# A change to a kernel

A Trainium2 kernel in raw Bass. Each change is traced through the code before it is run; then its result is given, and at the end why.

## The inputs

From the reference program:

~~~python
D_MODEL = 1024
BATCH = 1
SEQ = 512
DEPTH = 1
DEC_BATCH = 8
DEC_SEQ = 1
PAST_LEN = 4096
PAGE_SIZE = 128
MIX_WIDTH = D_MODEL
POOL_WIDTH = MIX_WIDTH // 2
POOL_GROUPS = 4
POOL_GROUP_DIM = POOL_WIDTH // POOL_GROUPS
POOL_WINDOWS = (2, 4, 8, 16)
POOL_BUF = max(POOL_WINDOWS) - 1
MLSTM_WIDTH = MIX_WIDTH - POOL_WIDTH
MLSTM_HEADS = 4
MLSTM_HEAD_DIM = MLSTM_WIDTH // MLSTM_HEADS
MLSTM_CHUNK = 64
N_MEM = 256
CA_HEADS = 4
CA_HEAD_DIM = D_MODEL // CA_HEADS
N_GROUPS = 4
EXPERTS_PER_GROUP = 4
N_EXPERTS = N_GROUPS * EXPERTS_PER_GROUP
TOP_K = 2
D_EXPERT = D_MODEL // 4
ALPHA = (2 * DEPTH) ** 0.25
BETA = (8 * DEPTH) ** -0.25
LN_EPS = 1e-5
GATE_OFF = POOL_WIDTH + 4 * MLSTM_WIDTH
IN_COLS = GATE_OFF + 2 * MLSTM_HEADS
kernel_name = "hymba_pool_mlstm_memxattn_hmoe_step"
F32 = jnp.float32
~~~

The reference program's inputs, by name, type and shape:

~~~text
x_prompt: float32 [1, 512, 1024]
x_sample: float32 [8, 1, 1024]
mem_prompt: float32 [1, 256, 1024]
cache_pool: float32 [1, 8, 15, 512]
state_mlstm_C: float32 [1, 8, 4, 128, 128]
state_mlstm_n: float32 [1, 8, 4, 128]
state_mlstm_m: float32 [1, 8, 4]
cache_mem_k: float32 [1, 8, 256, 4, 256]
cache_mem_v: float32 [1, 8, 256, 4, 256]
emb_ln_g: float32 [1024]
emb_ln_b: float32 [1024]
w_in: float32 [1, 1024, 2568]
b_i: float32 [1, 4]
b_f: float32 [1, 4]
pool_w: float32 [1, 4, 128, 128]
pool_scale: float32 [1, 512]
mlstm_norm_g: float32 [1, 512]
w_out: float32 [1, 1024, 1024]
ln1_g: float32 [1, 1024]
ln1_b: float32 [1, 1024]
ca_wq: float32 [1, 1024, 1024]
ca_wk: float32 [1, 1024, 1024]
ca_wv: float32 [1, 1024, 1024]
ca_wo: float32 [1, 1024, 1024]
ln2_g: float32 [1, 1024]
ln2_b: float32 [1, 1024]
w_gr: float32 [1, 1024, 4]
b_gr: float32 [1, 4]
w_er: float32 [1, 1024, 16]
b_er: float32 [1, 16]
w_gate: float32 [1, 16, 1024, 256]
w_up: float32 [1, 16, 1024, 256]
w_down: float32 [1, 16, 256, 1024]
ln3_g: float32 [1, 1024]
ln3_b: float32 [1, 1024]
~~~

## The kernel

This version passes the check below. Parts that the changes do not touch are left out, as marked.

~~~python
import numpy as np
import concourse.bass as bass
from concourse import mybir
from contextlib import ExitStack
F32 = mybir.dt.float32
BF16 = mybir.dt.bfloat16
U32 = mybir.dt.uint32
I32 = mybir.dt.int32
ALU = mybir.AluOpType
ACT = mybir.ActivationFunctionType
AX = mybir.AxisListType.X
D = 1024
NP_, NS = 512, 8
NTOK = NP_ + NS
TR = 128
# ... lines 16 to 18 left out
PROMPT = [0, 1, 2, 4]
NQT = len(PROMPT)
LAST_NORM = [3, 0, 1, 2, 4]
KC = D // 128
H, HD = 4, 128
PW = 512
NPOOL = 15
# ... lines 26 to 32 left out
WR = 3
# ... lines 34 to 60 left out
GRP = [(0, 312), (312, 208)]
# ... lines 62 to 65 left out
PADC = 16
# ... lines 67 to 102 left out
def layer_kernel(nc, a, o):
    (o_xp, o_xs, o_ppool, o_pC, o_pn, o_pm, o_pmk, o_pmv, o_spool, o_sC, o_sn, o_sm) = o
    ctx = ExitStack()
    with ctx:
        def sb(name, shape, dt=F32):
            return ctx.enter_context(nc.sbuf_tensor(name, shape, dt))
        def sem(name):
            return ctx.enter_context(nc.semaphore(name))
# ... lines 111 to 123 left out
        wring = sb("wring", [128, WR, KC, 512])
# ... lines 125 to 144 left out
        P = sb("P", [128, 21038])
# ... lines 146 to 150 left out
        ident = con[:, 0:128]
# ... lines 152 to 156 left out
        uT = view(0, 4 * uw, "p (g c) -> p g c", g=4)
# ... lines 158 to 172 left out
        mixT = view(16878, 4160, "p (k c) -> p k c", k=KC)
        memn = view(16878, 2048, "p (m d) -> p m d", m=2)
# ... lines 175 to 226 left out
        gu_slots += [xT.rearrange("p k c -> p (k c)")[:, 0:2 * KC * DE], view(16878, 2 * KC * DE)]
        CHOICE_SLOT = 1
        loads_of = lambda t: 16 if t in (0, 1) else 32
        second_choice = gu_slots[CHOICE_SLOT].rearrange("p (t d) -> p t d", t=NQT)
        gu = [x.rearrange("p (g k f) -> p g k f", g=2, k=KC) for x in gu_slots]
        dn = [view(2 * D * n, 2 * D, "p (f d) -> p f d", f=2) for n in range(WR)]
        dn += [mkT.rearrange("p k m -> p (k m)").rearrange("p (f d) -> p f d", f=2), mv[:, :, :]]
        cache = smp[0:NS * NPOOL, 0:512]
        un = smp[:, 0:512]
        qsn, ksn, vsn, n0 = [smp[0:NS, 512 * i:512 * (i + 1)] for i in range(1, 5)]
        qs2 = smp[0:NS, 0:D]
        ctxs = smp[:, 2048:2304]
        cross_rows = smp[0:NS, 1120:1120 + D]
# ... lines 240 to 262 left out
        chosen = smp[0:1, 2462:2462 + NSORT].bitcast(I32)
        eps = sb("eps", [128, 1])
        act_full, act_free, dve_full, dve_free = sem("act_full"), sem("act_free"), sem("dve_full"), sem("dve_free")
# ... lines 266 to 272 stand in the diff
        x3_centred, x3_scaled, last_ready, x_out, half_out = [sem(s) for s in ("x3_centred", "x3_scaled", "last_ready", "x_out", "half_out")]
        var_ready, rstd_ready = sem("var_ready"), sem("rstd_ready")
        out_done, beta_out = sem("out_done"), sem("beta_out")
# ... lines 276 to 323 left out
        at, used = {}, {}
        def wcols(w, c0, n=512):
            return w[0].rearrange("(k p) c -> p k c", p=128)[:, :, c0:c0 + n]
        BLOCKS = [("wk0", wcols(a["ca_wk"], 0)), ("wk1", wcols(a["ca_wk"], 512)),
# ... lines 328 to 334 left out
        BI = {name: i for i, (name, _) in enumerate(BLOCKS)}
# ... lines 336 to 377 left out
        def add_windows(add, g, link):
            src = uT[:, g]
            for j in range(g + 1):
                d, s = pp[:, j % 2], 1 << j
                ins = add(d[:, PADC:PADC + NP_], src[:, PADC:PADC + NP_], src[:, PADC - s:PADC + NP_ - s], ALU.add)
# ... lines 383 to 387 left out
        def _(pe):
            na, nd = [0], [0]
            def bank_a():
                k = na[0]
                na[0] += 1
# ... lines 393 to 395 left out
            def bank_d():
                k = nd[0]
                nd[0] += 1
                if k >= 3:
                    pe.wait_ge(dve_free, k - 2)
                return RING_D[k % 3]
            mm = nc.tensor.matmul
            def use_block(name):
                i = BI[name]
                pe.wait_ge(blk_in[i % WR], 16 * (i // WR + 1))
                return wring[:, i % WR]
            def contract(out, lhs, rhs, n=KC):
                for k in range(n):
                    last = mm(out, lhs(k), rhs(k), start=(k == 0), stop=(k == n - 1))
                return last
            def project(name, cts, src=xT, groups=GRP):
                w = use_block(name)
                for ct in cts:
                    for c0, cn in groups:
                        bk = bank_a()
                        last = contract(bk[:, 0:cn], lambda k: w[:, k, ct * 128:ct * 128 + 128],
# ... lines 417 to 426 stand in the diff
            def memory_block(name, m, between=None):
                w = wring[:, 0] if name == "wk0" else use_block(name)
                bk = bank_a()
                for k in range(KC):
                    if k == 5 and between:
                        between()
                    if name == "wk0" and m == 0 and k % 2 == 0:
                        if k < 6:
                            pe.wait_ge(wk_in[k // 2], 16)
                        else:
                            use_block(name)
                    last = mm(bk[:, :], memT[:, k, m * 128:m * 128 + 128], w[:, k, :], start=(k == 0), stop=(k == KC - 1))
                last.then_inc(act_full, 1)
                used[BI[name]] = (act_full, na[0])
                at["memory", name, m] = na[0]
            def transpose_cache():
                pe.wait_ge(cache_in, 16)
                bk = bank_d()
                n = NS * NPOOL
                for g in range(4):
                    last = nc.tensor.transpose(bk[:, g * n:g * n + n], cache[:, g * 128:g * 128 + 128], ident[0:n, 0:n])
                last.then_inc(dve_full, 1)
            def transpose_keys(m):
                pe.wait_ge(act_free, at["memory", "wk1", m])
                for q in range(2):
                    bk = bank_a()
                    for k in range(4):
                        last = nc.tensor.transpose(bk[:, k * 128:k * 128 + 128], mkn[:, m, (4 * q + k) * 128:(4 * q + k + 1) * 128], ident)
                    last.then_inc(act_full, 1)
            def transpose_x(t, ready, nth=None):
                pe.wait_ge(ready, t + 1 if nth is None else nth + 1)
                n = rows_of(t)
                for q in range(2):
                    bk = bank_a()
                    for k in range(4):
                        last = nc.tensor.transpose(bk[:, k * n:k * n + n], xn[0:n, t, (4 * q + k) * 128:(4 * q + k + 1) * 128], ident[0:n, 0:n])
                    last.then_inc(act_full, 1)
                at["x2 rows", t] = na[0]
            turn_memory(0, (bank_a(), bank_d()))
            second = (bank_a(), bank_d())
# ... lines 467 to 482 left out
            memory_block("wv1", 1)
            transpose_cache()
            transpose_x(4, x0_ready)
# ... lines 486 to 492 stand in the diff
                    for g in range(4):
                        k = 2 * g + j
                        last = mm(bk[32 * g:32 * g + 32, 0:cn], wg[:, 8 * k:8 * k + 32], xT[:, k, c0:c0 + cn], start=(j == 0), stop=(j == 1))
                last.then_inc(act_full, 1)
            gate_parts = na[0]
            def product(name, p, halves=(0, 1)):
                w, x = factors(name)[p]
                n = parts_width(name, p)
                if p == 1:
                    use_block(name)
# ... lines 503 to 511 left out
                for i in halves:
# ... lines 513 to 515 left out
                    bank = part_bank(name, p, i)
                    for k in range(4):
                        if name in ROWS:
                            last = mm(bank[:, 0:n], x[:, k, 128 * i:128 * i + 128], w[:, k, :], start=(k == 0), stop=(k == 3))
                        else:
                            last = mm(bank[:, 0:n], w[:, k, 128 * i:128 * i + 128], x[:, k, :], start=(k == 0), stop=(k == 3))
                    last.then_inc(part_full, 1)
                used[BI[name]] = (part_full, made[name, 4, 1] + 1)
            pe.wait_ge(dve_free, nd[0])
            product("q", 1)
            pe.wait_ge(act_free, gate_parts)
            for c0, cn in GRP:
                bk = bank_a()
                mm(bk[0:36, 0:cn], con[:, 340:376], parts[:, c0:c0 + cn], start=True, stop=True).then_inc(act_full, 1)
# ... lines 530 to 551 left out
            nc.tensor.transpose(bk[0:NS, 44:48], frow[:, NP_:NTOK], ident[0:4, 0:4]).then_inc(dve_full, 1)
            at["gcol"] = nd[0]
            for src in (qT, kT):
# ... lines 555 to 557 left out
                last.then_inc(dve_full, 1)
            pe.wait_ge(act_free, sample_values)
            bk = bank_d()
            for h in range(H):
                last = nc.tensor.transpose(bk[:, h * NS:h * NS + NS], vsn[:, h * 128:h * 128 + 128], ident[0:NS, 0:NS])
            last.then_inc(dve_full, 1)
            offs = [0]
            for t in range(NQT):
                offs.append(offs[-1] + NP_ - t * TR)
            def scores(h):
                for t in range(NQT):
                    bk = bank_d()
                    mm(bk[:, 0:NP_ - t * TR], kT[:, h, t * TR:t * TR + TR], qT[:, h, t * TR:NP_], start=True, stop=True).then_inc(dve_full, 1)
                    at["scores", h, t] = nd[0]
                bk = bank_d()
                for t in range(NQT):
                    last = nc.tensor.transpose(bk[:, t * 128:t * 128 + 128], kT[:, h, t * TR:t * TR + TR], ident)
                last.then_inc(dve_full, 1)
                at["keys", h] = nd[0]
            def numerators(h):
                for j in range(NQT):
                    pe.wait_ge(sel_done, NQT * h + j + 1)
                    bk = bank_a()
                    for i in range(j + 1):
                        c0 = offs[i] + (j - i) * TR
                        last = mm(bk[:, 0:HD + 1], pst[:, c0:c0 + TR], vn[:, i, h, :], start=(i == 0), stop=(i == j))
                    last.then_inc(act_full, 1)
                at["numerators", h] = na[0]
            def state(h):
                pe.wait_ge(dve_free, at["keys", h])
                bk = bank_d()
                for i in range(NQT):
                    last = mm(bk[:, 0:HD + 1], kw[:, i, :], vn[:, i, h, :], start=(i == 0), stop=(i == NQT - 1))
                last.then_inc(dve_full, 1)
                at["state", h] = nd[0]
            def transpose_heads(h, bk=None):
                pe.wait_ge(hn_ready, h + 1)
                bk = bk or bank_d()
                for t in range(NQT):
                    last = nc.tensor.transpose(bk[:, t * TR:t * TR + TR], hn[:, h % 2, t, 0:HD], ident)
# ... lines 598 to 604 stand in the diff
                last.then_inc(dve_full, 1)
                at["last u", i] = nd[0]
# ... lines 607 to 643 stand in the diff
                for h in range(H):
                    last = nc.tensor.transpose(bk[:, h * HD:h * HD + HD], stateT[:, h, :], ident)
                last.then_inc(act_full, 1)
                at["states"] = na[0]
            def rows_project(t, names, src, between=None):
                for name in names:
                    w = use_block(name)
                    bk = bank_d()
                    for k in range(KC):
                        if k == KC // 2 and between:
                            between()
                        last = mm(bk[:, :], src[:, k, START[t]:START[t] + TR], w[:, k, :], start=(k == 0), stop=(k == KC - 1))
                    last.then_inc(dve_full, 1)
                    used[BI[name]] = (dve_full, nd[0])
            def rows_samples(names, src):
                ws = [use_block(name) for name in names]
                bk = bank_a()
                for k in range(KC):
                    for g in range(4):
                        last = mm(bk[32 * g:32 * g + NS, 0:256], src[:, k, NP_:NTOK], ws[g // 2][:, k, g % 2 * 256:g % 2 * 256 + 256],
# ... lines 664 to 687 stand in the diff
            bk = bank_d()
            for h in range(H):
                last = nc.tensor.transpose(bk[0:NS, h * 128:h * 128 + 128], cq[:, h, :], ident)
            last.then_inc(dve_full, 1)
            rows_project(2, WO, mixT)
            transpose_x(1, x1_ready)
            pe.wait_ge(samples_dve, HEADS_READY)
            bk = bank_d()
            for h in range(H):
                last = nc.tensor.transpose(bk[:, h * NS:h * NS + NS], vsn[:, h * 128:h * 128 + 128], ident[0:NS, 0:NS])
            last.then_inc(dve_full, 1)
            samples_mixed = nd[0]
            rows_project(4, WO, mixT)
            transpose_x(2, x1_ready)
            pe.wait_ge(dve_free, samples_mixed)
            rows_samples(WO, mixT)
            for name in WO:
                used[BI[name]] = (act_full, na[0])
            pe.wait_ge(act_free, at["x2 rows", 2])
            pe.wait_ge(dve_free, nd[0])
            product("wq0", 1)
            transpose_x(4, x1_ready, 3)
            at["x1 prompt"] = na[0]
# ... lines 711 to 713 left out
            at["x1 turned"] = na[0]
# ... lines 715 to 720 left out
            for q in range(2):
                bk = bank_a()
                for k in range(4):
                    last = nc.tensor.transpose(bk[0:NS, k * 128:k * 128 + 128], qcT[:, 4 * q + k, NP_:NTOK], ident)
# ... lines 725 to 736 left out
            def transpose_probs(n):
# ... lines 738 to 741 left out
                last.then_inc(dve_full, 1)
# ... lines 743 to 766 left out
            def transpose_sample_scores():
# ... lines 768 to 771 left out
                last.then_inc(dve_full, 1)
                at["sample scores"] = nd[0]
            def transpose_sample_probs():
# ... lines 775 to 778 left out
                last.then_inc(dve_full, 1)
# ... lines 780 to 807 left out
            def router_rows(t, bk=None):
# ... lines 809 to 811 left out
                mm(bk[0:n, 0:20], lgT[:, t % 2, 0:n], con[:, 376:396], start=True, stop=True).then_inc(dve_full, 1)
                at.setdefault(("router rows", t), nd[0])
            def count_choices(n):
# ... lines 815 to 818 left out
                last.then_inc(dve_full, 1)
# ... lines 820 to 828 left out
            def count_last():
# ... lines 830 to 835 left out
                last.then_inc(dve_full, 1)
            def pick_tokens():
# ... lines 838 to 843 left out
                last.then_inc(dve_full, 1)
# ... lines 845 to 855 left out
            def spare():
                pe.wait_ge(act_free, na[0] - 2)
# ... lines 858 to 897 left out
            pe.wait_ge(act_free, na[0])
# ... lines 899 to 906 left out
            pe.wait_ge(act_free, na[0])
# ... lines 908 to 921 left out
            pe.wait_ge(dve_free, nd[0])
            pe.wait_ge(act_free, na[0])
# ... lines 924 to 1005 left out
            with pe.If(over > 0):
                with pe.Fori(0, NE) as e:
                    pe.wait_ge(ov_w, e * 48 + 48)
                    for c in range(NCH):
                        n = e * NCH + c
                        pe.wait_ge(ov_x, n * 16 + 16)
                        for q in range(2):
                            for j in range(4):
                                kk = 4 * q + j
                                last = nc.tensor.transpose(ps[q][:, j * C:j * C + C], xg[:, 0, kk * 128:kk * 128 + 128], ident)
# ... lines 1016 to 1020 left out
                        for f in range(2):
                            last = nc.tensor.transpose(HT[0][:, f * C:f * C + C], hrow[:, 0, f * 128:f * 128 + 128], ident)
                        last.then_inc(ov_pe, 1)
                        pe.wait_ge(ov_dve, n * 4 + HIDDEN_COPIED)
                        for q in range(2):
                            for f in range(2):
                                last = mm(YB[q][:, :], hT[:, 0, f, :], dn[0][:, f, q * 512:q * 512 + 512], start=(f == 0), stop=(f == 1))
                        last.then_inc(ov_pe, 1)
        @block.sync
        def _(sp):
            def block_load(i):
                if i >= WR:
                    sp.wait_ge(*used[i - WR])
                sp.dma_start(wring[:, i % WR], BLOCKS[i][1]).then_inc(blk_in[i % WR], 16)
# ... lines 1035 to 1042 left out
                s = n % WS
                sp.dma_start(gu[s][:, 0], one_expert(gate_w, e)).then_inc(gu_in[s], 16)
                sp.dma_start(gu[s][:, 1], one_expert(up_w, e)).then_inc(gu_in[s], 16)
            def down_load(e, n):
# ... lines 1047 to 1053 stand in the diff
            block_load(1)
            xp = a["x_prompt"][0]
            for t in PROMPT:
                sp.dma_start(xn[:, t, :], xp[START[t]:START[t] + TR, :]).then_inc(x_in, 16)
            sp.dma_start(xn[0:NS, SAMPLES, :], a["x_sample"][:, 0, :]).then_inc(x_in, 16)
# ... lines 1059 to 1061 left out
            sp.dma_start(cache, a["cache_pool"][0].rearrange("b r c -> (b r) c")).then_inc(cache_in, 16)
            for i in range(3, BI["wc0"] + 1):
# ... lines 1064 to 1072 left out
            block_load(BI["wc1"])
# ... lines 1074 to 1081 left out
            sp.wait_ge(*used[NB - WR])
# ... lines 1083 to 1088 left out
            for n in range(1, NFULL):
                sp.wait_ge(*used[NB - WR + n])
# ... lines 1091 to 1121 left out
            with sp.If(over > 0):
                sp.wait_ge(x_out, 16)
                sp.wait_ge(half_out, 16)
                sp.wait_ge(rows_out, 16 * NQT)
# ... lines 1126 to 1145 left out
                for t in range(NT):
                    n = rows_of(t)
                    sp.dma_start(centred3[0:n, t, :], x2_d[START[t]:START[t] + n, :]).then_inc(x_in, 16)
                for i, t in enumerate(LAST_NORM):
# ... lines 1150 to 1156 left out
            sp.wait_ge(rows_out, 16 * NQT)
# ... lines 1158 to 1166 left out
        def _(act):
# ... lines 1168 to 1172 left out
                nf[0] += 1
                act.wait_ge(act_full, k + 1)
                return RING_A[k % 3]
            def link(ins):
# ... lines 1177 to 1183 stand in the diff
            act.dma_start(con[:, 128:COLS], a["consts"][:, 128:COLS]).then_inc(con_in, 16)
            def take_memory(name, hf, m):
                dstn = mkn if name == "k" else mv
                bk = full()
# ... lines 1188 to 1225 left out
            act.wait_ge(small_in, 16 * 13)
# ... lines 1227 to 1236 left out
            A(trow[:, 0:NP_], trow[:, 0:NP_], ACT.Exp, scale=-1.0).then_inc(rows_act, 1)
# ... lines 1238 to 1243 left out
            for t in range(NQT):
                offs.append(offs[-1] + NP_ - t * TR)
            def take_projection(dstn, cts, scale, groups=GRP, off=0):
                for ct in cts:
                    for c0, cn in groups:
                        bk = full()
                        A(dstn[:, ct, off + c0:off + c0 + cn], bk[:, 0:cn], ACT.Copy, scale=scale).then_inc(act_free, 1)
            def weights(h):
# ... lines 1252 to 1254 left out
                for t in range(NQT):
                    bias = gcol[:, 4 * t + h:4 * t + h + 1]
                    A(wcol[:, t, h:h + 1], mb[:, NP_ - 1:NP_], ACT.Exp, bias=bias)
                    ins = A(pst[:, offs[t]:offs[t + 1]], mb[:, t * TR:NP_], ACT.Exp, bias=bias)
                    ins.then_inc(wexp_done, 1)
            def take_numerators(h):
                if h >= 2:
                    act.wait_ge(dve_full, at["heads", h - 2])
                for j in range(NQT):
                    bk = full()
                    A(hn[:, h % 2, j, :], bk[:, 0:HD + 1], ACT.Copy).then_inc(act_free, 1)
            def take_og(cts):
                for ct in cts:
                    for c0, cn in GRP:
                        bk = full()
                        A(sgT[:, ct, c0:c0 + cn], bk[:, 0:cn], ACT.Exp, scale=-1.0).then_inc(act_free, 1)
# ... lines 1271 to 1273 left out
                link(A(x, x, ACT.Ln, bias=1.0))
                A(x, x, ACT.Exp, scale=-1.0).then_inc(sig_done, 1)
            weights(0)
# ... lines 1277 to 1297 stand in the diff
            def take_states():
                bk = full()
                A(stateC, bk[:, :].rearrange("p (h k) -> p h k", h=H), ACT.Copy).then_inc(act_free, 1)
# ... lines 1301 to 1327 left out
            NQ = NQT * 4
# ... lines 1329 to 1343 left out
            def take_router(t):
                n = rows_of(t)
                bk = full()
                if t >= 2:
                    act.wait_ge(dve_full, at["router rows", t - 2])
# ... lines 1349 to 1362 left out
            def turn_x(t):
                n = rows_of(t)
                act.wait_ge(x2_ready, t + 1)
                A(xturn[0:n, t], xn[0:n, t, :].rearrange("p (q k) -> p k q", k=KC), ACT.Copy).then_inc(x2_turned, 1)
# ... lines 1367 to 1444 left out
            for i, t in enumerate(LAST_NORM):
# ... lines 1446 to 1450 left out
                A(r, square3[0:n, t:t + 1], ACT.Sqrt, scale=1.0 / D, bias=eps[0:n, :]).then_inc(x3_root, 1)
# ... lines 1452 to 1457 left out
            act.dma_start(o_xp[0, START[t]:START[t] + TR, 512:D], centred3[:, t, 512:D]).then_inc(half_out, 16)
            with act.If(over > 0):
# ... lines 1460 to 1463 left out
                act.wait_ge(x_in, 80 + 16 * NT)
                for t in range(NT):
                    n = rows_of(t)
                    turned = centred3[0:n, t, :].rearrange("p (k q) -> p k q", k=KC)
                    A(xn[0:n, t, :].rearrange("p (q k) -> p k q", k=KC), turned, ACT.Copy, scale=ALPHA).then_inc(xa_ready, 1)
                for i, t in enumerate(LAST_NORM):
# ... lines 1470 to 1473 left out
                    A(rstd[0:n, t:t + 1], square3[0:n, t:t + 1], ACT.Sqrt, scale=1.0 / D, bias=eps[0:n, :]).then_inc(x3_root, 1)
        @block.vector
        def _(dve):
# ... lines 1477 to 1479 left out
            def full():
                k = nf[0]
                nf[0] += 1
                dve.wait_ge(dve_full, k + 1)
                return RING_D[k % 3]
            def link(ins):
                steps[0] += 1
                ins.then_inc(dve_step, 1)
                dve.wait_ge(dve_step, steps[0])
# ... lines 1489 to 1513 left out
            dve.wait_ge(x_in, 80)
# ... lines 1515 to 1517 left out
            def sum_weights(name, n, after=None):
# ... lines 1519 to 1523 left out
                if n == 1:
                    dve.wait_ge(blk_in[BI[name] % WR], 16 * (BI[name] // WR + 1))
# ... lines 1526 to 1593 left out
                sum_weights("q", n)
            bk = full()
            cT = bk[:, 0:4 * NS * NPOOL].rearrange("p (g b r) -> p g b r", g=4, b=NS)
            for g in range(4):
# ... lines 1598 to 1604 stand in the diff
            for p in STEPS[1:]:
                add_parts("q", p, qT, HD ** -0.5)
                if p in (2, 6, 7, 5):
                    sum_weights("k", {2: 1, 6: 2, 7: 3, 5: 4}[p])
# ... lines 1609 to 1612 left out
            link(V.tensor_tensor_scan(brow[:, 0:NP_], frow[:, 0:NP_], zrow[:, 0:NP_], 0.0, ALU.add, ALU.add))
            link(V.tensor_tensor(irow[:, 0:NP_], irow[:, 0:NP_], brow[:, 0:NP_], ALU.subtract))
            link(V.tensor_tensor_scan(mrow[:, 0:NP_], irow[:, 0:NP_], irow[:, 0:NP_], 0.0, ALU.max, ALU.max))
            link(V.tensor_tensor(trow[:, 0:NP_], brow[:, 0:NP_], mrow[:, 0:NP_], ALU.add))
            V.tensor_copy(colv[0:4, 11:12], trow[:, NP_ - 1:NP_]).then_inc(rows_dve, 1)
            V.tensor_scalar(mrow[:, 0:NP_], mrow[:, 0:NP_], -1.0, None, ALU.mult).then_inc(rows_dve, 1)
# ... lines 1619 to 1645 left out
            def products(h):
                for t in range(NQT):
                    bk = full()
                    dve.wait_ge(wexp_done, NQT * h + t + 1)
                    blk = pst[:, offs[t]:offs[t + 1]]
                    V.tensor_tensor(blk, bk[:, 0:NP_ - t * TR], blk, ALU.mult).then_inc(dve_free, 1)
# ... lines 1652 to 1679 left out
            def head_norm1(h):
# ... lines 1681 to 1688 left out
                link(V.tensor_tensor(x[:, :, 0:HD], x[:, :, 0:HD], d0.unsqueeze(2).broadcast_to([128, NQT, HD]), ALU.mult))
                for t in range(NQT):
                    last = V.bn_stats(hst[:, t, :], x[:, t, 0:HD])
                link(last)
                for t in range(NQT):
                    last = V.bn_aggr(hagg[:, t, :], hst[:, t, :])
                last.then_inc(hs_var, 1)
            def head_norm2(h):
                dve.wait_ge(hs_rstd, h + 1)
                dve.wait_ge(hs_var, h + 1)
                for t in range(NQT):
                    x = hn[:, h % 2, t, 0:HD]
                    last = V.tensor_scalar(x, x, hagg[:, t, 0:1], den[:, 1, t:t + 1], ALU.subtract, ALU.mult)
                last.then_inc(hn_ready, 1)
            def take_heads(h):
                bk = full()
                dve.wait_ge(sig_done, h // 2 + 1)
                V.scalar_tensor_tensor(mixT[:, 4 + h, 0:NP_], bk[:, :], colv[:, 4 + h:5 + h], sgT[:, h, 0:NP_], ALU.mult, ALU.mult).then_inc(dve_free, 1)
            def carried(b):
                dve.wait_ge(c_in[BUF[b]], 32 * (earlier(b) + 1))
                for h in range(H):
                    last = V.tensor_tensor_reduce(out=Cq_b[BUF[b]][:, h, :], in0=Cs[BUF[b]][:, h, :], in1=Cq_b[BUF[b]][:, h, :], scale=1.0, scalar=0.0,
                                                  op0=ALU.mult, op1=ALU.add, accum_out=cq[:, h, b:b + 1])
                last.then_inc(cq_done, 1)
            def take_last(i):
                bk = full()
                V.tensor_copy(un[0:NPOOL + NS, 256 * i:256 * i + 256], bk[0:NPOOL + NS, 0:256]).then_inc(dve_free, 1)
            def pool_diff(g):
                w = 2 << g
# ... lines 1718 to 1724 stand in the diff
                us = uT[:, g, PADC + NP_:PADC + NTOK]
                link(V.tensor_tensor(s[:, 0:16], s[:, 0:16], invc[:, g, :], ALU.mult))
                V.scalar_tensor_tensor(u[:, 16:], s[:, 16:], 1.0 / w, u[:, 16:], ALU.mult, ALU.subtract)
                V.tensor_tensor(u[:, 0:16], s[:, 0:16], u[:, 0:16], ALU.subtract)
                link(V.tensor_tensor(csum[:, g, :], csum[:, g, :], us, ALU.add))
# ... lines 1730 to 1765 stand in the diff
                V.tensor_copy(rt[0:n, t, 0:20], bk[0:n, 0:20]).then_inc(dve_free, 1)
            def residual(t, signal, between=(), meanwhile=None):
                for q in range(2):
                    if q == 1:
# ... lines 1770 to 1783 left out
            dve.wait_ge(gb_in, 32)
            residual(0, x1_ready)
            carried(7)
# ... lines 1787 to 1883 left out
            def choose(n):
                rows, r, one = routing(n)
                gmax, m1, m2, acc, first = one["gmax"], one["m1"], one["m2"], one["acc"], one["first"]
                g, e16, gx, og, o1, o2, ein = [r[:, lo:hi] for lo, hi in ((0, 4), (4, 20), (20, 24), (24, 28), (28, 32), (32, 36), (36, 40))]
# ... lines 1888 to 1936 left out
            dve.wait_ge(gb_in, 64)
# ... lines 1938 to 1957 left out
            def choose_last():
# ... lines 1959 to 1962 left out
                g, gx, og, o1, o2, ein = [r[:, :, lo:hi] for lo, hi in ((0, 4), (20, 24), (24, 28), (28, 32), (32, 36), (36, 40))]
# ... lines 1964 to 2068 left out
            def expert_out(p):
# ... lines 2070 to 2073 left out
                V.tensor_scalar(ysb[:, p % 3, 512:D], ps[5][:, :], entry(p)[:, 1:2], None, ALU.mult).then_inc(y_dve, 1)
# ... lines 2075 to 2099 left out
            dve.wait_ge(gb_in, 96)
# ... lines 2101 to 2110 left out
            for i, t in enumerate(LAST_NORM):
# ... lines 2112 to 2131 left out
                V.tensor_scalar(mean3[0:n, t:t + 1], part3[0:n, t, 0:1], part3[0:n, t, 1:2], -1.0 / D, ALU.add, ALU.mult).then_inc(x3_mean, 1)
# ... lines 2133 to 2140 left out
            with dve.If(over > 0):
                for i in range(3):
                    dve.wait_ge(y_out[i], 16 * SCATTERS[i])
                with dve.Fori(0, NE * NCH) as n:
# ... lines 2145 to 2159 left out
                    V.tensor_scalar(ysb[:, 0, 512:D], ps[5][:, :], list1[:, 1:2], None, ALU.mult).then_inc(ov_dve, 1)
                    dve.wait_ge(ov_out, n * 16 + 16)
                for i, t in enumerate(LAST_NORM):
# ... lines 2163 to 2167 left out
                    V.tensor_scalar(mean3[0:n, t:t + 1], part3[0:n, t, 0:1], -1.0 / D, None, ALU.mult).then_inc(x3_mean, 1)
# ... lines 2169 to 2176 left out
        def _(pool):
            G = nc.gpsimd
            steps = [0]
            def link(ins):
# ... lines 2181 to 2186 stand in the diff
            G.memset(wr[:, 20 * KC:], 0.0)
            G.memset(colv[:, 10:11], 0.0)
            link(G.memset(wg[:, 8 * KC:], 0.0))
            col = lambda ap: ap.rearrange("(c one) -> c one", one=1)
            pool.dma_start(colv[0:4, 8:9], col(a["b_i"][0])).then_inc(small_in, 16)
            pool.dma_start(colv[32:36, 9:10], col(a["b_f"][0])).then_inc(small_in, 16)
            pool.dma_start(colv[0:4, 10:11], col(a["b_gr"][0])).then_inc(small_in, 16)
            pool.dma_start(colv[4:20, 10:11], col(a["b_er"][0])).then_inc(small_in, 16)
            for g in range(4):
                pool.dma_start(colv[:, g:g + 1], col(a["pool_scale"][0, g * 128:g * 128 + 128])).then_inc(small_in, 16)
                pool.dma_start(colv[:, 4 + g:5 + g], col(a["mlstm_norm_g"][0, g * 128:g * 128 + 128])).then_inc(small_in, 16)
# ... lines 2198 to 2200 left out
            def norm_rstd(t):
# ... lines 2202 to 2205 left out
                link(G.tensor_scalar(x, agg[0:n, 1:2], LN_EPS, None, ALU.add))
                G.tensor_tensor(x, x, half[0:n, 0:1], ALU.pow).then_inc(rstd_ready, 1)
# ... lines 2208 to 2210 left out
            pool.dma_start(wg[:, 0:8 * KC].rearrange("p (k c) -> p k c", k=KC), win[:, :, GO:GO + 8]).then_inc(wgr_in, 16)
            wr_k = wr[:, 0:20 * KC].rearrange("p (k c) -> p k c", k=KC)
            pool.dma_start(wr_k[:, :, 0:4], a["w_gr"][0].rearrange("(k p) c -> p k c", p=128)).then_inc(wgr_in, 16)
            pool.dma_start(wr_k[:, :, 4:20], a["w_er"][0].rearrange("(k p) c -> p k c", p=128)).then_inc(wgr_in, 16)
            pool.dma_start(poolw[:, :, :], a["pool_w"][0].rearrange("g c e -> c g e")).then_inc(small_in, 16)
            for t in range(1, NT):
                norm_rstd(t)
            G.memset(tokz[:, :, :, 1:2], 0.0)
            for w in (0, 2):
                G.iota(tokz[:, :, :, w].bitcast(I32), pattern=[[0, R // 128], [0, NE]], base=NOROW, channel_multiplier=0).then_inc(memset_done, 1)
            pool.wait_ge(memset_done, 2)
            pool.dma_start(lst_d.rearrange("(p r) w -> p (r w)", p=128), tokz.bitcast(U32).rearrange("p j e w -> p (j e w)")).then_inc(lst_zero, 16)
            def masks(h):
# ... lines 2224 to 2226 left out
                for t in range(NQT):
                    pool.wait_ge(dve_free, at["scores", h, t])
                    blk = pst[:, offs[t]:offs[t] + TR]
                    G.affine_select(blk, blk, pattern=[[1, TR]], compare_op=ALU.is_ge, fill=0.0, base=0, channel_multiplier=-1).then_inc(sel_done, 1)
            def head_rstd(h, n, m):
                pool.wait_ge(hs_var, h + 1)
                link(G.tensor_scalar(den[0:n, 1, 0:m], hagg[0:n, 0:m, 1:2].rearrange("p t c -> p (t c)"), LN_EPS, None, ALU.add))
                G.tensor_tensor(den[0:n, 1, 0:m], den[0:n, 1, 0:m], half[0:n, 0:m], ALU.pow).then_inc(hs_rstd, 1)
# ... lines 2235 to 2245 left out
            def update_state(b):
# ... lines 2247 to 2250 left out
                G.tensor_tensor(c, c, wv, ALU.mult)
                link(G.tensor_tensor(k, k, vv, ALU.mult))
                G.tensor_tensor(c, c, k, ALU.add).then_inc(cupd_done, 1)
                pool.wait_ge(cupd_done, b + 1)
                pool.dma_start(o_sC[0, b].rearrange("h v k -> v h k"), c).then_inc(c_store[BUF[b]], 16)
            def window_sums():
                pool.wait_ge(act_free, at["u", 0])
                G.tensor_tensor(sums0, uT[:, 0, PADC:PADC + NP_], uT[:, 0, PADC - 1:PADC + NP_ - 1], ALU.add).then_inc(usum_done, 1)
            link(G.memset(zeros, 0.0))
            pool.wait_ge(blk_in[BI["v"] % WR], 16 * (BI["v"] // WR + 1))
            zero_rows = y_d.rearrange("(p r) (c k) -> p (r c) k", p=104, k=256)
            pool.dma_start(zero_rows, zeros[0:104].unsqueeze(1).broadcast_to(list(zero_rows.shape))).then_inc(zero_out, 16)
            pool.dma_start(o_xp[0, 0:(NQT - 1) * TR, :], a["ln3_b"][0].partition_broadcast((NQT - 1) * TR)).then_inc(beta_out, 16)
# ... lines 2264 to 2267 left out
            pool.dma_start(mask_d, mrow[:, 0:NP_]).then_inc(mask_out, 16)
# ... lines 2269 to 2271 left out
            pool.wait_ge(*used[BI["k"]])
            G.memset(vn[:, :, :, HD:HD + 1], 1.0).then_inc(memset_done, 1)
            pool.wait_ge(*used[BI["v"]])
            G.memset(uT[:, :, 0:PADC], 0.0).then_inc(memset_done, 1)
            G.memset(pp[:, :, 0:PADC], 0.0).then_inc(memset_done, 1)
# ... lines 2277 to 2279 left out
            pool.dma_start(qk_d[:, 512:1024], ksn).then_inc(bounce, 16)
            pool.dma_start(swc_d, sg8[:, 16:20]).then_inc(bounce, 16)
            pool.dma_start(o_sn[0].rearrange("b h k -> b (h k)"), n0).then_inc(sn_out, 16)
# ... lines 2283 to 2307 stand in the diff
                pool.dma_start(gb[:, 1, :], a[bname][0].partition_broadcast(128)).then_inc(gb_in, 16)
            pool.wait_ge(act_full, at["states"])
            norm_vectors("ln1_g", "ln1_b")
            states_out()
            load_state(7)
            pool.wait_ge(dve_free, at["last u", 0])
            pool.dma_start(o_ppool[0, 0], un[0:NPOOL, :]).then_inc(un_out, 16)
            pool.dma_start(o_spool[0, :, NPOOL - 1, :], un[NPOOL:NPOOL + NS, :]).then_inc(un_out, 16)
            pool.dma_start(o_spool[0, :, 0:NPOOL - 1, :], a["cache_pool"][0, :, 1:NPOOL, :]).then_inc(un_out, 16)
            norm_rstd(0)
            update_state(7)
            norm_rstd(1)
            head_rstd(4, NS, H)
# ... lines 2321 to 2327 left out
            pool.dma_start(sortc, a["consts"][:, SORT0:SORT0 + SORTC]).then_inc(sortc_in, 16)
            for b in range(NS):
# ... lines 2330 to 2332 left out
                G.tensor_tensor(x, x, qb[:, b % 4:b % 4 + 1].broadcast_to([128, 2, D]), ALU.mult).then_inc(kq_done, 1)
            pool.wait_ge(sq2_out, 16)
            pool.wait_ge(dve_free, at["probs", 4 * NQT - 1])
            G.memset(paz, 0.0).then_inc(tok_ready, 1)
            for w, second in ((0, 0), (2, NTOK)):
                G.iota(tokg[:, 0:SAMPLES, :, w].bitcast(I32), pattern=[[TR, SAMPLES], [second, 2]], base=0, channel_multiplier=1).then_inc(tok_ready, 1)
                for t in (SAMPLES, 4):
                    G.iota(tokg[:, t, :, w].bitcast(I32), pattern=[[second, 2]], base=START[t], channel_multiplier=1).then_inc(tok_ready, 1)
            pool.wait_ge(tok_ready, 7)
            def gather(p):
# ... lines 2343 to 2347 left out
                pool.indirect_dma_start(out=xg[:, s, :], out_offset=None, in_=x2_d, bounds_check=NTOK - 1, oob_is_err=False,
# ... lines 2349 to 2373 left out
            def scatter(p):
                pool.wait_ge(y_act, p + 1)
                pool.wait_ge(y_dve, p + 1)
                pool.indirect_dma_start(out=y_d, out_offset=bass.IndirectOffsetOnAxis(ap=entry(p)[:, 2:3].bitcast(U32), axis=0),
                                        in_=ysb[:, p % 3, :], in_offset=None, bounds_check=2 * NTOK - 1, oob_is_err=False).then_inc(y_out[p % 3], 16)
# ... lines 2379 to 2425 left out
            with pool.If(over > 0):
# ... lines 2427 to 2430 left out
                def step(i, done):
                    G.tensor_tensor(turn[:, i:i + 1], turn[:, 3:4], turn[:, 3:4], ALU.mult).then_inc(done, 1)
# ... lines 2433 to 2435 left out
                with pool.Fori(0, NE * NCH) as n:
# ... lines 2437 to 2442 left out
                    pool.indirect_dma_start(out=y_d, out_offset=bass.IndirectOffsetOnAxis(ap=list1[:, 2:3].bitcast(U32), axis=0),
                                            in_=ysb[:, 0, :], in_offset=None, bounds_check=2 * NTOK - 1, oob_is_err=False).then_inc(ov_out, 16)
# ... lines 2445 to 2462 left out
~~~

## The check

Each version is built for the chip and then run in the instruction-level simulator with its race detector on. The run must end, and the outputs must be finite and agree with the reference within bounds. A version can fail by a data race, a semaphore race, a deadlock, NaN or inf, wrong values, a read of memory that it has not written, or a refusal by the build. The simulator fills memory that was never written with NaN and refuses most reads of bytes that still belong to an earlier tile. The race detector takes semaphore waits and drains, with what follows from them, as order. Queue order serves between TensorE's matmuls and transposes, except in the row-tile case below; on another engine it does not order a compute instruction's write after an earlier compute instruction's read, whatever the distance. It also counts as data races, when nothing orders them, two engines on one PSUM bank and 32-partition quadrant, reads included; two matmuls from different row tiles of one tiling mode into one bank and quadrant; and two Pool instructions in which different Q7 cores both read or both write the same 16 partitions, the cores being counted from each operand's start partition. A wait on an engine's compute instruction covers its earlier compute instructions. Most reads of SBUF or PSUM bytes last written under another tensor's name are refused, padding included.

## Change 1, to the kernel above

~~~diff
--- before.py
+++ after.py
@@ -266,7 +266,8 @@
         dve_step, act_step, pool_step = sem("dve_step"), sem("act_step"), sem("pool_step")
         mem_in = [sem(f"mem_in{m}") for m in range(2)]
         wk_in = [sem(f"wk_in{q}") for q in range(3)]
-        ident_in, con_in, x_in, gb_in, small_in, cache_in = [sem(s) for s in ("ident_in", "con_in", "x_in", "gb_in", "small_in", "cache_in")]
+        HALF_MEMORY, CONSTANTS = 16, 32
+        ident_ready, con_in, x_in, gb_in, small_in, cache_in = [sem(s) for s in ("ident_ready", "con_in", "x_in", "gb_in", "small_in", "cache_in")]
         wgr_in, st_in, emb_in = sem("wgr_in"), sem("st_in"), sem("emb_in")
         blk_in = [sem(f"blk_in{i}") for i in range(WR)]
         x0_ready, x1_ready, x2_ready, rows_out = sem("x0_ready"), sem("x1_ready"), sem("x2_ready"), sem("rows_out")
@@ -417,10 +418,12 @@
                                         lambda k: src[:, k, c0:c0 + cn])
                         last.then_inc(act_full, 1)
                 used[BI[name]] = (act_full, na[0])
-            pe.wait_ge(ident_in, 16)
+            pe.wait_ge(ident_ready, 1)
             def turn_memory(m, banks):
                 pe.wait_ge(mem_in[m], 16)
                 for q in range(2):
+                    if (m, q) == (0, 1):
+                        pe.wait_ge(con_in, HALF_MEMORY)
                     for k in range(4):
                         last = nc.tensor.transpose(banks[q][:, k * 128:k * 128 + 128], memn[:, m, (4 * q + k) * 128:(4 * q + k + 1) * 128], ident)
                     last.then_inc(act_full if q == 0 else dve_full, 1)
@@ -486,7 +489,7 @@
             at["x0 turned"] = na[0]
             pe.wait_ge(act_free, na[0])
             pe.wait_ge(wgr_in, 48)
-            pe.wait_ge(con_in, 16)
+            pe.wait_ge(con_in, CONSTANTS)
             for c0, cn in GRP:
                 bk = bank_a()
                 for j in range(2):
@@ -598,7 +601,7 @@
                 last.then_inc(dve_full, 1)
                 at.setdefault(("heads", h), nd[0])
             def transpose_last(i):
-                pe.wait_ge(act_free, at["u", i])
+                pe.wait_ge(act_free, at["u", 2 * i + 1])
                 bk = bank_d()
                 for g in range(2):
                     last = nc.tensor.transpose(bk[0:NPOOL + NS, g * 128:g * 128 + 128], uT[:, 2 * i + g, PADC + NP_ - NPOOL:PADC + NTOK], ident)
@@ -607,37 +610,43 @@
             pe.wait_ge(memset_done, 5)
             pe.wait_ge(*taken["v", 4, 1])
             scores(0)
-            project("og", (0, 1))
-            at["og", 0] = na[0]
+            project("og", (0,))
             numerators(0)
             state(0)
+            project("og", (1,))
             scores(1)
-            project("og", (2, 3))
-            at["og", 1] = na[0]
+            project("og", (2,))
             transpose_heads(0)
             numerators(1)
             state(1)
+            project("og", (3,))
             scores(2)
-            project("u", (2, 3))
-            at["u", 1] = na[0]
+            def project_u(g):
+                project("u", (g,))
+                at["u", g] = na[0]
+            project_u(2)
             transpose_heads(1)
-            transpose_last(1)
             numerators(2)
             state(2)
+            project_u(3)
             scores(3)
-            project("u", (0, 1))
-            at["u", 0] = na[0]
+            project_u(0)
             transpose_heads(2)
             at["heads", 2] = nd[0]
-            transpose_last(0)
+            transpose_last(1)
             numerators(3)
             state(3)
-            for i, g in enumerate((2, 3, 1, 0)):
+            project_u(1)
+            transpose_heads(3)
+            at["heads", 3] = nd[0]
+            def pool_product(i, g):
                 pe.wait_ge(dif_done, i + 1)
                 for c0, cn in GRP:
                     bk = bank_a()
                     mm(bk[:, 0:cn], poolw[:, g, :], uT[:, g, PADC + c0:PADC + c0 + cn], start=True, stop=True).then_inc(act_full, 1)
-            at["pool"] = na[0]
+            for i, g in enumerate((2, 3, 0)):
+                pool_product(i, g)
+            transpose_last(0)
             def turn_states():
                 pe.wait_ge(dve_free, at["state", 3])
                 bk = bank_a()
@@ -664,24 +673,25 @@
                                   start=(k == 0), stop=(k == KC - 1))
                 last.then_inc(act_full, 1)
             WO = ("wo0", "wo1")
+            def wo_steps(bank, name, ks):
+                w = wring[:, BI[name] % WR]
+                for k in ks:
+                    if k == 7:
+                        pe.wait_ge(dve_free, at["heads", 3])
+                    last = mm(bank[:, :], mixT[:, k, 0:TR], w[:, k, :], start=(k == 4), stop=(k == 1))
+                return last
             pe.wait_ge(dve_free, at["heads", 2])
-            head_bank = bank_d()
-            at["heads", 3] = nd[0]
-            banks = []
             for name in WO:
-                banks.append(bank_d())
-                w = use_block(name)
-                for k in (4, 5, 6, 2, 3, 1, 0):
-                    if k == 2:
-                        pe.wait_ge(act_free, at["pool"])
-                    mm(banks[-1][0:TR, :], mixT[:, k, 0:TR], w[:, k, :], start=(k == 4), stop=False)
-                if name == "wo0":
-                    transpose_heads(3, head_bank)
-                    turn_states()
-            pe.wait_ge(dve_free, at["heads", 3])
-            for name, bk in zip(WO, banks):
-                w = wring[:, BI[name] % WR]
-                mm(bk[0:TR, :], mixT[:, KC - 1, 0:TR], w[:, KC - 1, :], start=False, stop=True).then_inc(dve_full, 1)
+                use_block(name)
+            wo_banks = [bank_d() for name in WO]
+            wo_steps(wo_banks[0], "wo0", (4, 5, 6, 7))
+            pool_product(3, 1)
+            at["pool"] = na[0]
+            turn_states()
+            wo_steps(wo_banks[1], "wo1", (4, 5, 6, 7))
+            pe.wait_ge(act_free, at["pool"])
+            for name, bank in zip(WO, wo_banks):
+                wo_steps(bank, name, (2, 3, 0, 1)).then_inc(dve_full, 1)
             rows_project(1, WO, mixT)
             transpose_x(0, x1_ready)
             pe.wait_ge(cq_done, NS)
@@ -1047,7 +1057,7 @@
                 sp.dma_start(dn[n % WS], one_expert(down_w, e)).then_inc(dn_in[n % WS], 16)
             def memory_load(m):
                 sp.dma_start(memn[:, m, :], a["mem_prompt"][0, m * 128:m * 128 + 128, :]).then_inc(mem_in[m], 16)
-            memory_load(0)
+            sp.dma_start(memn[:, 0, 0:512], a["mem_prompt"][0, 0:128, 0:512]).then_inc(mem_in[0], 16)
             for q in range(4):
                 sp.dma_start(wring[:, 0, 2 * q:2 * q + 2, :], BLOCKS[0][1][:, 2 * q:2 * q + 2, :]).then_inc(wk_in[q] if q < 3 else blk_in[0], 16)
             memory_load(1)
@@ -1177,7 +1187,7 @@
                 steps[0] += 1
                 ins.then_inc(act_step, 1)
                 act.wait_ge(act_step, steps[0])
-            act.dma_start(ident, a["consts"][:, 0:128]).then_inc(ident_in, 16)
+            act.dma_start(memn[:, 0, 512:D], a["mem_prompt"][0, 0:128, 512:D]).then_inc(con_in, 16)
             for m in range(2):
                 bk = full()
                 A(memT[:, 0:4, m * 128:m * 128 + 128], bk[:, :].rearrange("p (k c) -> p k c", k=4), ACT.Copy).then_inc(act_free, 1)
@@ -1277,21 +1287,25 @@
             act.wait_ge(samples_dve, GATES_DIFFER)
             A(sg8[:, 12:20], sg8[:, 12:20], ACT.Exp)
             A(sg8[:, 20:24], sg8[:, 8:12], ACT.Exp, scale=-1.0).then_inc(samples_act, 1)
-            take_og((0, 1))
+            take_og((0,))
             take_numerators(0)
             weights(1)
+            take_og((1,))
             finish_og((0, 1))
-            take_og((2, 3))
+            take_og((2,))
             take_numerators(1)
             weights(2)
+            take_og((3,))
             finish_og((2, 3))
-            take_projection(uT, (2, 3), 1.0, off=PADC)
+            take_projection(uT, (2,), 1.0, off=PADC)
             take_numerators(2)
             weights(3)
-            take_projection(uT, (0, 1), 1.0, off=PADC)
+            take_projection(uT, (3,), 1.0, off=PADC)
+            take_projection(uT, (0,), 1.0, off=PADC)
             take_numerators(3)
+            take_projection(uT, (1,), 1.0, off=PADC)
             act.wait_ge(c_store[0], 16 * BUF.count(0))
-            for g in (2, 3, 1, 0):
+            for g in (2, 3, 0, 1):
                 for c0, cn in GRP:
                     bk = full()
                     A(mixT[:, g, c0:c0 + cn], bk[:, 0:cn], ACT.Copy, scale=colv[:, g:g + 1]).then_inc(act_free, 1)
@@ -1598,7 +1612,7 @@
                 w = 2 << g
                 last = V.tensor_reduce(csum[:, g, :], cT[:, g, :, NPOOL - (w - 1):NPOOL], AX, ALU.add)
             last.then_inc(dve_free, 1)
-            dve.wait_ge(con_in, 16)
+            dve.wait_ge(con_in, CONSTANTS)
             V.tensor_copy(trib[:, :], con[:, 128:128 + TR])
             dve.wait_ge(act_free, at["x0 turned"])
             sum_tokens("q", (0, WIDE), 0, True)
@@ -1718,7 +1732,7 @@
                 if g == 0:
                     dve.wait_ge(usum_done, 1)
                 else:
-                    dve.wait_ge(act_free, at["u", g // 2])
+                    dve.wait_ge(act_free, at["u", g])
                     link(add_windows(V.tensor_tensor, g, link))
                 s = pp[:, g % 2, PADC:PADC + NP_] if g > 0 else sums0
                 u = uT[:, g, PADC:PADC + NP_]
@@ -1730,36 +1744,36 @@
                 V.scalar_tensor_tensor(us, csum[:, g, :], 1.0 / w, us, ALU.mult, ALU.subtract).then_inc(dif_done, 1)
             head_norm1(0)
             take_state(0)
+            head_norm2(0)
             products(1)
             carried(0)
             carried(1)
-            head_norm2(0)
             take_heads(0)
             head_norm1(1)
             take_state(1)
+            head_norm2(1)
             products(2)
             carried(2)
             carried(3)
-            head_norm2(1)
             take_heads(1)
-            take_last(1)
             head_norm1(2)
             take_state(2)
+            pool_diff(2)
+            head_norm2(2)
             products(3)
-            head_norm2(2)
-            pool_diff(2)
             carried(4)
+            carried(5)
             pool_diff(3)
-            carried(5)
             take_heads(2)
-            take_last(0)
-            pool_diff(1)
+            take_last(1)
             pool_diff(0)
             head_norm1(3)
             take_state(3)
             head_norm2(3)
+            take_heads(3)
+            pool_diff(1)
+            take_last(0)
             carried(6)
-            take_heads(3)
             def take_logits(t):
                 bk = full()
                 n = rows_of(t)
@@ -2181,6 +2195,9 @@
                 steps[0] += 1
                 ins.then_inc(pool_step, 1)
                 pool.wait_ge(pool_step, steps[0])
+            link(G.memset(ident, 1.0))
+            link(G.affine_select(ident, ident, pattern=[[1, 128]], compare_op=ALU.is_ge, fill=0.0, base=0, channel_multiplier=-1))
+            G.affine_select(ident, ident, pattern=[[-1, 128]], compare_op=ALU.is_ge, fill=0.0, base=0, channel_multiplier=1).then_inc(ident_ready, 1)
             link(G.memset(half[:, :], -0.5))
             G.memset(eps[:, :], LN_EPS)
             G.memset(onesb[:, :], 1.0)
@@ -2283,25 +2300,25 @@
             pool.dma_start(o_sm[0], sg8[:, 8:12]).then_inc(out_done, 16)
             pool.wait_ge(bounce, 48)
             pool.dma_start(wcb[:, :, :].rearrange("p b h -> p (b h)"), swc_d.rearrange("b h -> (b h)").partition_broadcast(128)).then_inc(bounce, 16)
+            head_rstd(0, TR, NQT)
             pool.wait_ge(bounce, 64)
             pool.wait_ge(lst_zero, 16)
             pool.wait_ge(zero_out, 16)
             load_state(0)
             load_state(1)
-            head_rstd(0, TR, NQT)
             masks(1)
             for h in (0, 1):
                 update_state(2 * h)
                 update_state(2 * h + 1)
+                head_rstd(h + 1, TR, NQT)
                 load_state(2 * h + 2)
                 load_state(2 * h + 3)
-                head_rstd(h + 1, TR, NQT)
                 masks(h + 2)
             update_state(4)
+            window_sums()
             update_state(5)
-            window_sums()
+            head_rstd(3, TR, NQT)
             load_state(6)
-            head_rstd(3, TR, NQT)
             update_state(6)
             def norm_vectors(gname, bname):
                 pool.dma_start(gb[:, 0, :], a[gname][0].partition_broadcast(128)).then_inc(gb_in, 16)
~~~

### Trace

1. Hunks in order.
- Semaphores: `ident_in` becomes `ident_ready`; `HALF_MEMORY, CONSTANTS = 16, 32` on `con_in`.
- PE head: waits `ident_ready` 1, and `con_in` 16 before the (0, 1) half of `turn_memory`.
- PE gates: `con_in` 32 instead of 16.
- `transpose_last(i)`: waits `at["u", 2 * i + 1]`.
- PE main order: `og` and `u` are projected per column tile; heads 3, the pool products and `transpose_last` move.
- WO: two banks, `wo_steps`, k order 4, 5, 6, 7, 2, 3, 0, 1.
- SP: loads only columns 0:512 of `memn` half 0.
- ACT: loads columns 512:D on `con_in`; the take order is split per tile.
- DVE: `con_in` 32; `pool_diff` waits per g; the head, pool and `take_last` order changes.
- Pool: builds `ident`; `head_rstd`, `window_sums` and loads move.

2. Identity on Pool. `G.memset(ident, 1.0)` and the first `affine_select` are linked. The first keeps column − partition ≥ 0 and the second keeps partition − column ≥ 0, so only the diagonal stays 1. The last one increments `ident_ready`, and PE waits for 1. `ident` is `con[:, 0:128]`, and the ACT DMA writes `con[:, 128:COLS]`, which is disjoint. All bytes are written under the name `con`, in SBUF, which Pool may write. This part closes at `pe.wait_ge(ident_ready, 1)`.

3. The `con_in` count. On ACT the printed lines are adjacent: `act.dma_start(memn[:, 0, 512:D], ...).then_inc(con_in, 16)` and then `act.dma_start(con[:, 128:COLS], ...).then_inc(con_in, 16)`. Nothing waits between them, so both are in flight on one semaphore. The total is 32. `pe.wait_ge(con_in, HALF_MEMORY)` wants 16. Can the constants' increments help meet it? The Trainium skill's page on DMA bandwidth and descriptors says a DMA's 16 counts come from engines that finish independently, that completion is not FIFO per issuing engine, and that two in-flight DMAs on one semaphore can pass an intermediate wait early. For example, 9 counts from the memory half and 7 from the constants make 16 while seven engines' shares of `memn[:, 0, 512:1024]` are still outstanding. In the extreme, all 16 come from the constants.

4. Does another edge order that load before the transposes? `turn_memory(0, ...)` first waits `mem_in[0]` 16, which now counts only SP's columns 0:512. For q = 1, k = 0..3 the transposes read columns 512..1023, and the only wait for those is `con_in` 16. `ident_ready` comes from Pool and says nothing of ACT's DMA. So the wait of 16 is ambiguous, right at the head of the run. The neighbouring code gives each partial chunk its own semaphore (`wk_in[q]`), and the shared printed ones wait for totals (`x_in` 80 for five loads, `wgr_in` 48). The waits for 32 on PE and DVE are totals and are unambiguous. The finding is a wait that different increments can meet.

5. Ring A order. PE makes og0, numerators 0, og1, og2, numerators 1, og3, u2, numerators 2, u3, u0, numerators 3, u1, pool 2, 3, 0, pool 1, states. ACT takes og (0,), numerators 0, og (1,), og (2,), numerators 1, og (3,), u2, numerators 2, u3, u0, numerators 3, u1, then pool (2, 3, 0, 1) and states. The sequences agree at first, middle and last trips. `finish_og((0, 1))` comes after og1 is taken.

6. Ring D order. PE: scores and keys 0, state 0, scores and keys 1, heads 0, state 1, scores and keys 2, heads 1, state 2, scores and keys 3, heads 2, last 1, state 3, heads 3, last 0, wo0, wo1. DVE: state 0, products 1, heads 0, state 1, products 2, heads 1, state 2, products 3, heads 2, last 1, state 3, heads 3, last 0. These match, the tail of `products` being left out.

7. Is there a cycle among Pool, DVE and PE? `head_norm2(0)` needs `head_rstd(0)`, now before the bounce waits. `head_rstd(1)` needs `head_norm1(1)`, which follows `carried(1)` and `take_heads(0)`; states 0 and 1 are loaded before it. `products(2)` precedes `masks(2)`, and states 2 and 3 are loaded before that mask, so `carried(2)` can run. `head_rstd(2)` precedes the load of 4, and `carried(4)` follows `head_norm2(2)`. `window_sums` waits for u0, and `update_state(5)` follows `carried(5)`. `head_rstd(3)` needs `head_norm1(3)`, after `pool_diff(0)`, whose sums are issued earlier. No cycle shows in the printed lines; the head of `update_state` and `load_state` is left out.

8. WO accumulation. k = 4 starts and k = 1 stops, with 7 guarded by `at["heads", 3]` and 2, 3, 0, 1 by `at["pool"]`. The two groups lie in two ring banks, so neither start clears the other's bits. `.then_inc(dve_full, 1)` is on each last matmul, in bank order, so this closes.

9. The cache tail. `transpose_last(1)` reads raw `uT[:, 2:4, PADC + 497 : PADC + 520]`. `pool_diff(g)` writes `u[:, 16:]` and `us` in place, over those same columns. Formerly `take_last(1)` stood before `pool_diff(2)` on DVE, so the transpose came first. Now DVE runs `pool_diff(2)`, `head_norm2(2)`, products 3, `pool_diff(3)`, and only then `take_last(1)`. On PE, `transpose_last(1)` follows `transpose_heads(2)`, which waits `hn_ready` 3 from `head_norm2(2)`. So tile 2 has certainly been overwritten with differences: wrong pool caches.

10. For tile 3, `pool_diff(3)` waits `act_free` at u3, and the transpose waits the same event. The bank wait reaches back to a bank drained in `products(3)`, ahead of `pool_diff(3)`. No edge orders DVE's write with PE's read, which is a data race. `transpose_last(0)` is alike: it follows `dif_done` 3, so tile 0 is already differenced, while `pool_diff(1)` stands after `take_heads(3)`, unordered with it.

11. Weighing. Two faults stand. The `uT` order gives a data race and wrong values, but in the middle of the run. The `con_in` wait of 16 is among PE's first instructions, with both DMAs outstanding on every schedule, so it is met first. The forecast is a failure as a semaphore race at `pe.wait_ge(con_in, HALF_MEMORY)`. The data race on `uT` is the next candidate if the detector should take the two ACT loads as ordered.

Verdict before the run: it fails with a semaphore race (chance of passing: 3 in 100).

### Result

The version failed with a data race.

~~~text
RaceCondition: Single-core race (core 0)
WRITE(P) without proper synchronization with prior op READ(P) which is PE instruction #580, but this WRITE is only synchronized with PE instructions through #558.
Prior Instruction I-833 :  PE Matmult out=[dt.float32@ps3_set+128:[[512, 23], [1, 128]]] in=[dt.float32@con_set:[[534, 128], [1, 128]], dt.float32@P_set+2121:[[21038, 128], [1, 23]]] start_tensor_calc=True stop_tensor_calc=True is_transpose=True tile_size=(128, 32) tile_position=(0, 0)  update:S[dve_full]++1
Current Instruction I-4534 : DVE TensorScalarPtr wait:S[dve_step]>=57 out=[dt.float32@P_set+1640:[[21038, 128], [1, 496]]] in=[dt.float32@P_set+13044:[[21038, 128], [1, 496]], 0.0625, dt.float32@P_set+1640:[[21038, 128], [1, 496]]] op0=AluOpType.mult reverse0=False op1=AluOpType.subtract reverse1=False apply_transpose=False is_tensor_scalar_addr=False is_scalar_tensor_tensor=True is_tensor_tensor_scan=False negate_second_output=False 
~~~

## Trying a fix

Step 10 found this: factor 0.0625 and `P+1640` mark DVE's `pool_diff(3)`; `P+2121`, 23 wide, is PE #580 in `transpose_last(1)`, beyond DVE's known #558. Both raw tails must be transposed before differencing (steps 9, 10). Step 3's ambiguous `con_in` count is mended too.

~~~diff
--- before.py
+++ after.py
@@ -267,5 +267,5 @@
         mem_in = [sem(f"mem_in{m}") for m in range(2)]
         wk_in = [sem(f"wk_in{q}") for q in range(3)]
-        HALF_MEMORY, CONSTANTS = 16, 32
+        HALF_MEMORY, CONSTANTS, mem_half = 16, 16, sem("mem_half")
         ident_ready, con_in, x_in, gb_in, small_in, cache_in = [sem(s) for s in ("ident_ready", "con_in", "x_in", "gb_in", "small_in", "cache_in")]
         wgr_in, st_in, emb_in = sem("wgr_in"), sem("st_in"), sem("emb_in")
@@ -424,5 +424,5 @@
                 for q in range(2):
                     if (m, q) == (0, 1):
-                        pe.wait_ge(con_in, HALF_MEMORY)
+                        pe.wait_ge(mem_half, HALF_MEMORY)
                     for k in range(4):
                         last = nc.tensor.transpose(banks[q][:, k * 128:k * 128 + 128], memn[:, m, (4 * q + k) * 128:(4 * q + k + 1) * 128], ident)
@@ -630,12 +630,13 @@
             state(2)
             project_u(3)
+            transpose_last(1)
             scores(3)
             project_u(0)
             transpose_heads(2)
             at["heads", 2] = nd[0]
-            transpose_last(1)
             numerators(3)
             state(3)
             project_u(1)
+            transpose_last(0)
             transpose_heads(3)
             at["heads", 3] = nd[0]
@@ -647,5 +648,4 @@
             for i, g in enumerate((2, 3, 0)):
                 pool_product(i, g)
-            transpose_last(0)
             def turn_states():
                 pe.wait_ge(dve_free, at["state", 3])
@@ -1188,5 +1188,5 @@
                 ins.then_inc(act_step, 1)
                 act.wait_ge(act_step, steps[0])
-            act.dma_start(memn[:, 0, 512:D], a["mem_prompt"][0, 0:128, 512:D]).then_inc(con_in, 16)
+            act.dma_start(memn[:, 0, 512:D], a["mem_prompt"][0, 0:128, 512:D]).then_inc(mem_half, 16)
             for m in range(2):
                 bk = full()
@@ -1759,4 +1759,5 @@
             head_norm1(2)
             take_state(2)
+            take_last(1)
             pool_diff(2)
             head_norm2(2)
@@ -1766,12 +1767,11 @@
             pool_diff(3)
             take_heads(2)
-            take_last(1)
-            pool_diff(0)
             head_norm1(3)
             take_state(3)
+            take_last(0)
+            pool_diff(0)
             head_norm2(3)
             take_heads(3)
             pool_diff(1)
-            take_last(0)
             carried(6)
             def take_logits(t):
~~~

Each `take_last` now waits for its transposes before either of its tiles is differenced. Ring D agrees on both sides: state 2, last 1, products 3, heads 2, state 3, last 0, heads 3. The `dif_done` order stays 2, 3, 0, 1. `mem_half` costs one semaphore, and both DMA waits become totals. The risks are a left-out wait in `weights(3)`, on which `transpose_last(1)` now depends through ACT, and a later fault that the first race hid. Chance of passing: 73 in 100.

The patched version passed the check.

The run confirms that both `transpose_last` calls ahead of the in-place writes clear the race (not run on a chip). The patch cures it but adds more order than needed: `pool_diff(2)` now waits for `at["u", 3]`, `pool_diff(0)` for `at["u", 1]`, and PE waits for u3 before `scores(3)`. That gives up part of the per-tile overlap. "Step 3's ambiguous `con_in` count" is false: the constants load is issued after PE's wait of 16, so `mem_half` was not needed.

## Why change 1 failed

The rule, from the check, is that an overwrite on another engine must be ordered after the earlier read, by semaphore waits or drains and what follows from them; the wait on `at["u", 3]` orders both sides only after ACT's copy of the projection into `uT`. The kernel before the change had `take_last(1)` before `pool_diff(2)` and `take_last(0)` before `pool_diff(1)`. On a chip the Trainium skill's architecture page calls unsynced concurrent access a real hazard, and the code's own order overwrites tile 2 before its transpose.

The trace in hindsight. Step 10 found the reported pair and step 11 ranked it second. The false step is 3: "the printed lines are adjacent" and "Nothing waits between them".

The diff prints `for m in range(2):` with `bk = full()` directly after the new `memn` load, and `act.dma_start(con[:, 128:COLS], ...)` comes after that loop. The second `full()` waits for `act_full` 2. `turn_memory(0, ...)` gives only one such increment, at q = 0, and PE meets `pe.wait_ge(con_in, HALF_MEMORY)` before it gives another. So the constants load is issued only after the first 16 has arrived, and the two are never in flight together. Step 4's conclusion that the wait of 16 is ambiguous and step 11's ranking fall with it, and so does the try's remark that rests on step 3. Step 7 is also inexact where it puts `head_rstd(0)` "before the bounce waits": the call stands after `pool.wait_ge(bounce, 48)` and before the wait for 64, which does not change that step's conclusion.

The patched version moves the `memn` half to `mem_half`, so its pass does not test the shared count; the argument above rests on the printed lines. Step 9's ordered overwrite of tile 2 and step 10's remark on tile 0 are sound by the code, but no run reported them apart. The patched version transposes each pair of tiles before it differences either tile of that pair, so it removes those two as well.

To carry over. When two DMAs share a semaphore with a partial wait, trace whether the second can issue before that wait is met, through every wait between them on the issuing engine. When a consumer of a buffer is moved past an in-place update, check that the update is still ordered after the read.
